# A change to a kernel

A Trainium2 kernel in Tile for eight cores. Each change is traced through the code before it is run; then its result is given, and at the end why.

## The inputs

From the reference program:

~~~python
D_MODEL = 1024
BATCH = 1
SEQ = 2048
DEPTH = 1
CHUNK = 64
Q_BLOCK = 128
MEM_LEN = 256
EPS = 1e-6
MLA_HEADS = 4
MLA_Q_RANK = 256
MLA_KV_RANK = 128
MLA_NOPE = 64
MLA_ROPE = 32
MLA_V = 128
ROPE_THETA = 10000.0
FOX_HEADS = 4
FOX_DIM = 64
CHK_HEADS = 4
CHK_DIM = 64
CHK_LEFT = 8
BAND = (CHK_LEFT + 1) * CHUNK
REL_MAX = 128
REL_SIZE = (CHUNK - 1) + REL_MAX + 1
A_WIDTH = MLA_HEADS * MLA_V
B_WIDTH = FOX_HEADS * FOX_DIM
C_WIDTH = CHK_HEADS * CHK_DIM
MIX_WIDTH = A_WIDTH + B_WIDTH + C_WIDTH
IN_SIZES = (MLA_Q_RANK, MLA_KV_RANK, MLA_ROPE,
            B_WIDTH, B_WIDTH, B_WIDTH, FOX_HEADS,
            C_WIDTH, C_WIDTH, C_WIDTH)
IN_WIDTH = sum(IN_SIZES)
IN_SPLIT_POINTS = tuple(int(v) for v in np.cumsum(IN_SIZES)[:-1])
CROSS_HEADS = 4
CROSS_DIM = 128
CROSS_WIDTH = CROSS_HEADS * CROSS_DIM
FFN_HIDDEN = ((-(-(8 * D_MODEL) // 3) + 255) // 256) * 256
kernel_name = 'hybrid_mla_fox_chunkrel_block'
_drawn_inputs = setup_float32
def setup_float32(seed: int = 0) -> dict:
    key = jax.random.key(0)
    ks = jax.random.split(key, 24)
    def nrm(k, shape, fan_in):
        return jax.random.normal(k, shape, jnp.float32) * (fan_in ** -0.5)
    def gain(k, shape):
        return 1.0 + 0.05 * jax.random.normal(k, shape, jnp.float32)
    L = DEPTH
    return {
        'x': jax.random.normal(ks[0], (BATCH, SEQ, D_MODEL), jnp.float32),
        'mem': jax.random.normal(ks[1], (BATCH, MEM_LEN, D_MODEL), jnp.float32),
        'norm_mix': gain(ks[2], (L, D_MODEL)),
        'w_in': nrm(ks[3], (L, D_MODEL, IN_WIDTH), D_MODEL),
        'q_norm': gain(ks[4], (L, MLA_Q_RANK)),
        'w_uq': nrm(ks[5], (L, MLA_Q_RANK, MLA_HEADS * (MLA_NOPE + MLA_ROPE)), MLA_Q_RANK),
        'kv_norm': gain(ks[6], (L, MLA_KV_RANK)),
        'w_ukv': nrm(ks[7], (L, MLA_KV_RANK, MLA_HEADS * (MLA_NOPE + MLA_V)), MLA_KV_RANK),
        'f_bias': jax.random.uniform(ks[8], (L, FOX_HEADS), jnp.float32, minval=1.0, maxval=4.0),
        'rel_bias': 0.3 * jax.random.normal(ks[9], (L, CHK_HEADS, REL_SIZE), jnp.float32),
        'out_norm': gain(ks[10], (L, MIX_WIDTH)),
        'w_o': nrm(ks[11], (L, MIX_WIDTH, D_MODEL), MIX_WIDTH),
        'norm_cross': gain(ks[12], (L, D_MODEL)),
        'norm_mem': gain(ks[13], (L, D_MODEL)),
        'w_cq': nrm(ks[14], (L, D_MODEL, CROSS_WIDTH), D_MODEL),
        'w_ckv': nrm(ks[15], (L, D_MODEL, 2 * CROSS_WIDTH), D_MODEL),
        'w_co': nrm(ks[16], (L, CROSS_WIDTH, D_MODEL), CROSS_WIDTH),
        'norm_ffn': gain(ks[17], (L, D_MODEL)),
        'w_gu': nrm(ks[18], (L, D_MODEL, 2 * FFN_HIDDEN), D_MODEL),
        'w_down': nrm(ks[19], (L, FFN_HIDDEN, D_MODEL), FFN_HIDDEN),
        'final_norm': gain(ks[20], (D_MODEL,)),
    }
def setup_float32(seed=0):
    import zlib
    import numpy as np
    out = dict(_drawn_inputs(seed))
    spreads = {}
    factors = {'norm_cross': 8.0, 'norm_mem': 8.0, 'norm_ffn': 8.0}
    for name, (base, spread) in spreads.items():
        noise = np.random.default_rng([zlib.crc32(name.encode()), seed]).standard_normal(out[name].shape)
        drawn = base * np.exp(spread * noise) if base else spread * noise
        out[name] = jnp.asarray(drawn.astype(out[name].dtype))
    for name, factor in factors.items():
        out[name] = (out[name] * factor).astype(out[name].dtype)
    return out
def setup_inputs():
    return {k: jnp.asarray(v).astype(jnp.bfloat16) for k, v in setup_float32(0).items()}
~~~

## The kernel

This version passes the check below. Parts that the changes do not touch are left out, as marked.

~~~python
from contextlib import ExitStack
import ml_dtypes
import numpy as np
import concourse.bass as bass
from concourse import mybir
F16, BF, F32 = mybir.dt.float16, mybir.dt.bfloat16, mybir.dt.float32
ACT = mybir.ActivationFunctionType
OP = mybir.AluOpType
AX = mybir.AxisListType.X
GROUPS = [list(range(8))]
EPS = 1e-6
NEG = -1.0e30
S = 2048
D = 1024
# ... lines 15 to 17 left out
G_MIX, G_CROSS, G_MEM, G_FFN, G_OUT, G_Q, G_KV, G_N = 0, 8, 16, 24, 32, 40, 42, 43
# ... lines 19 to 21 left out
def _constants():
# ... lines 23 to 41 left out
    masks = np.concatenate(
# ... lines 43 to 47 left out
    rope = np.stack([np.concatenate([c, c]), np.concatenate([-s, s])], axis=1).astype(np.float32)
    eye = np.eye(128, dtype=np.float16)
    cst = np.concatenate([eye, eye[:, ::-1]], axis=1)
    tri = (k <= q).astype(np.float32)
    return masks, np.ascontiguousarray(rope), np.ascontiguousarray(cst), tri
def kernel(tc, ins, outs):
# ... lines 54 to 56 left out
    masks_d = nc.inline_tensor(masks_np, name="masks_c")
    rope_d = nc.inline_tensor(rope_np, name="rope_c")
    cst_d = nc.inline_tensor(cst_np, name="cst_c")
    tri_d = nc.inline_tensor(tri_np, name="tri_c")
# ... lines 61 to 63 left out
    sel_d = nc.inline_tensor(sel_np, name="sel_c")
    ext_d = nc.dram_tensor("ext_scratch", [1024], BF)
    nc.scalar.preload_act_table_set("natural_log_exp_and_others")
    es = ExitStack()
    psum = es.enter_context(tc.psum_pool(name="psum", bufs=1))
    per = es.enter_context(tc.sbuf_pool(name="per", bufs=1, side="left"))
    turn = [0]
    def pa(name):
        return psum.tile([128, 1024], F32, name=name, tag="a", bufs=2)
    def pbank(name, tag):
        return psum.tile([128, 512], F32, name=name, tag=tag, bufs=2)
    def pb(name):
        turn[0] += 1
        return pbank(name, "bc"[turn[0] % 2])
    def pt(name):
        turn[0] += 1
        return psum.tile([128, 8, 128], F16, name=name, tag="bc"[turn[0] % 2], bufs=2)
# ... lines 81 to 162 stand in the diff
        act(ss[:], ss[:], ACT.Exp, scale=-0.5)
    def rms_block(src, dst, junk, on_act=True):
        ss = stat.tile([128, 1], F32, name="ss", bufs=4)
        if on_act:
            act(junk, src, ACT.Square, accum_out=ss[:])
        else:
# ... lines 169 to 186 stand in the diff
    w_cq = wp.tile([128, 8, 512], BF, name="w_cq")
# ... lines 188 to 197 stand in the diff
    junk = ep.tile([128, D], BF, name="junk")
    junk2 = ep.tile([128, D], BF, name="junk2")
    hn = ep.tile([128, 2, D], F16, name="hn", tag="hn")
# ... lines 201 to 216 stand in the diff
            mm(lat[:, t * 256 : t * 256 + 256], w_in[:, k, t * 128 : t * 128 + 128], hT[:, k, :], start=(first and t == 0), stop=last, skip_group_check=True)
        mm(lkf[:, 0:256], w_in[:, k, 256:384], hT[:, k, :], start=first, stop=last, skip_group_check=True)
# ... lines 219 to 225 stand in the diff
                hT[:, k, :],
                start=(first and t % 2 == 0),
# ... lines 228 to 233 stand in the diff
    uqr = ep.tile([128, 8, 32], BF, name="uqr")
    uqv = w_uq[:].rearrange("p k (h n) -> p (k h) n", h=4)
    pool.tensor_copy(uqr[:, :, 0:16], uqv[:, :, 80:96])
    pool.tensor_copy(uqr[:, :, 16:32], uqv[:, :, 64:80])
    ukn = ep.tile([128, 4, 64], BF, name="ukn")
    pool.tensor_copy(ukn[:], w_ukv[:, :, 0:64])
    mn = ep.tile([128, 2, D], F16, name="mn", tag="hn")
    for b in range(2):
        rms_block(mem_t[:, b, :], mn[:, b, :], (junk, junk2)[b][:], on_act=(b == 0))
    pool.tensor_tensor(
        strip[:], strip[:], masks[:, 512:1280].rearrange("k (u q) -> k u q", u=6), OP.add
    )
    lsq = ep.tile([128, 3, 256], BF, name="lsq")
    act(lsq[:, 0:2], lat[:].rearrange("p (t n) -> p t n", t=2), ACT.Square)
    act(lsq[:, 2], lkf[:, 0:256], ACT.Square)
    z = ep.tile([128, 2, 4], F32, name="z")
    dve.tensor_tensor(
        z[:], lkf[:, 256:264].rearrange("t (b h) -> t b h", b=2), fb[:].unsqueeze(1).to_broadcast([128, 2, 4]), OP.add
# ... lines 252 to 287 stand in the diff
    mm(lss[:, 0:256], o256[:], lsq[:, 1, :], start=False, stop=True)
    mm(lss[:, 256:512], o128[:], lsq[:, 2, :], start=True, stop=True)
    lr = ep.tile([128, 512], F32, name="lr")
    act(lr[:], lss[:], ACT.Ln, bias=eps[:])
    act(lr[:], lr[:], ACT.Exp, scale=-0.5)
    cn = ep.tile([128, 3, 256], F16, name="cn")
    for t in range(3):
        dve.scalar_tensor_tensor(
            cn[:, t, :], (lat[:, t * 256 : t * 256 + 256] if t < 2 else lkf[:, 0:256]), g[:, G_Q + t : G_Q + t + 1],
            lr[:, (t // 2) * 256 : (t // 2) * 256 + 256], OP.mult, OP.mult,
        )
    za = ep.tile([128, 2, 4], F32, name="za")
    act(za[:], z[:], ACT.Abs)
    act(za[:], za[:], ACT.Exp, scale=-1.0)
    act(za[:], za[:], ACT.Ln, bias=one[:])
    dve.tensor_scalar(z[:], z[:], 0.0, None, OP.min)
    dve.tensor_tensor(z[:], z[:], za[:], OP.subtract)
# ... lines 305 to 326 stand in the diff
    ur = pa("ur")
    for h in range(4):
        for k in range(2):
            mm(uq[0:96, h * 256 : h * 256 + 256], w_uq[:, k, h * 96 : h * 96 + 96], cn[:, k, :], start=(k == 0), stop=(k == 1))
    for h in range(4):
        for k in range(2):
            mm(ur[64:96, h * 256 : h * 256 + 256], uqr[:, k * 4 + h, :], cn[:, k, :], start=(k == 0), stop=(k == 1))
    for gp in range(2):
        kn = pb("kn")
        mm(kn[:, 0:256], ukn[:, 2 * gp : 2 * gp + 2, :].rearrange("p h n -> p (h n)"), cn[:, 2, :], start=True, stop=True)
        for zz in range(2):
            h = 2 * gp + zz
            nc.scalar.copy(
                sm[0:64, 2 * h : 2 * h + 2, 128:384],
                kn[zz * 64 : zz * 64 + 64, 0:256].unsqueeze(1).to_broadcast([64, 2, 256]),
            )
    nc.scalar.copy(sm[0:64, :, 0:128], uq[0:64, :].rearrange("d (s t) -> d s t", s=8))
    qt = ep.tile([128, 4, 256], F32, name="qt")
    q2 = ep.tile([128, 4, 256], F32, name="q2")
    dve.tensor_tensor(qt[64:96], uq[64:96, :].rearrange("d (h t) -> d h t", h=4), cosb.unsqueeze(1).to_broadcast([32, 4, 256]), OP.mult)
    dve.tensor_tensor(q2[64:96], ur[64:96, :].rearrange("d (h t) -> d h t", h=4), sinb.unsqueeze(1).to_broadcast([32, 4, 256]), OP.mult)
    pool.tensor_tensor(kt[64:96, 0, :], kt[64:96, 0, :], kt[64:96, 1, :], OP.add)
    pool.tensor_copy(sm[64:96, :, 128:384], kt[64:96, 0, :].unsqueeze(1).to_broadcast([32, 8, 256]))
    dve.tensor_tensor(
        sm[64:96, :, 0:128], qt[64:96].rearrange("d h (p t) -> d (h p) t", p=2), q2[64:96].rearrange("d h (p t) -> d (h p) t", p=2), OP.add
    )
    for b in range(2):
# ... lines 354 to 369 stand in the diff
    for b in range(2):
        for k in range(8):
            mm(mkv[:, 256 + b * 128 : 384 + b * 128], mT[:, k, b * 128 : b * 128 + 128], w_ckv[:, k, :], start=(k == 0), stop=(k == 7))
    mk1 = ep.tile([128, 256], F32, name="mk1")
    smk = ep.tile([128, 256], F16, name="smk")
    dve.tensor_scalar(mk1[:], mkv[:, 0:256], sel[:, 0:1], None, OP.mult)
    dve.scalar_tensor_tensor(smk[:], mkv[:, 256:512], sel[:, 1:2], mk1[:], OP.mult, OP.add)
    with tc.collective(replica_groups=GROUPS, shared_outs=[kvr[:]], sems=1) as cc:
        i0 = cc.remote_dma_broadcast_einops(kvr[:], smk[:], remote_sem=cc.sems[0], repeat="R p f -> S p R f")
        cc.wait_inc(cc.sems[0], i0, acquire=[kvr[:]])
    early.close()
    nc.sync.dma_start(out=w_o[:, 0:4, :], in_=ins["w_o"][0, 0:512].rearrange("(k p) n -> p k n", p=128))
    nc.sync.dma_start(out=w_o[0:64, 4:8, :], in_=ins["w_o"][0, 512:768].rearrange("(k p) n -> p k n", p=64))
    nc.sync.dma_start(out=w_o[64:128, 4:8, :], in_=ins["w_o"][0, 768:1024].rearrange("(k p) n -> p k n", p=64))
    nc.sync.dma_start(out=w_cq[:], in_=ins["w_cq"][0].rearrange("(k p) n -> p k n", p=128))
    nc.sync.dma_start(out=w_co[:], in_=ins["w_co"][0].rearrange("(k p) n -> p k n", p=128))
    la = es.enter_context(tc.sbuf_pool(name="late", bufs=1, side="left"))
    x1 = la.tile([128, 2, D], F32, name="x1")
    w_dn = la.tile([128, NF, D], BF, name="w_dn")
    gu = es.enter_context(tc.sbuf_pool(name="gu", bufs=4, side="left"))
    wdn_r = ins["w_down"][0].rearrange("(f p) n -> p f n", p=128)
    wgu_r = ins["w_gu"][0].rearrange("(k p) (s n) -> p k s n", p=128, s=2)
    def load_gu(c):
        wg = gu.tile([128, 8, 2, 256], BF, name="wg")
        for s_ in range(2):
            nc.sync.dma_start(out=wg[:, :, s_, :], in_=wgu_r[:, :, s_, c * 256 : c * 256 + 256])
        return wg
    wgs = [load_gu(c) for c in range(4)]
    for lo in range(0, NF, 4):
# ... lines 399 to 411 left out
    def max_tile(kd, qv, kv, i, r0, n, mx, slot, bias):
        def run():
            t = pbank("mxs", "c")
            mm(t[:, 0 : n * 256], qv[0:kd, i, :], kv[0:kd, r0 : r0 + n, :], start=True, stop=True)
            for c, (lh, rh) in enumerate(bias):
                if lh is not None:
                    mm(t[:, c * 128 : c * 128 + 128], lh, rh, start=False, stop=True, skip_group_check=True)
            dve.tensor_reduce(mx[:, i, slot : slot + 1], t[:, 0 : n * 256], AX, OP.max)
        return run
    def causal_max(kd, qv, kv, mask, mx):
        steps = []
        for i in range(8):
            for r0 in range(0, i + 1, 2):
                n = min(2, i + 1 - r0)
                bias = []
                if r0 + n == i + 1:
                    bias = [(None, None)] * (2 * n - 2) + [(mask[:, 0, :], ident), (mask[:, 1, :], ident)]
                steps.append(max_tile(kd, qv, kv, i, r0, n, mx, r0 // 2, bias))
        return steps
    def causal_main(kd, qv, kv, mask, scale, pv, finish):
        steps = []
        for hf in range(2):
            na = 4 * hf + 4
            hold = {}
            for a in range(na):
                i0 = max(a, 4 * hf)
                n = 4 * hf + 4 - i0
                off = (i0 - 4 * hf) * 128
                def scores(a=a, i0=i0, n=n, hf=hf, hold=hold):
                    t = pa("st").rearrange("k (j q) -> k j q", j=2)
                    for jj in range(2):
                        mm(t[:, jj, 0 : n * 128], kv[0:kd, a, jj * 128 : jj * 128 + 128], qv[0:kd, i0 : i0 + n, :], start=True, stop=True)
                        if a >= 4 * hf:
                            mm(t[:, jj, 0:128], ident, mask[:, jj, :], start=False, stop=True, skip_group_check=True)
                    p = pp.tile([128, 2, 512], F16, name="p")
                    act(p[:, :, 0 : n * 128], t[:, :, 0 : n * 128], ACT.Exp, scale=scale)
                    hold[a] = p
                def values(a=a, n=n, off=off, na=na, hf=hf, hold=hold):
                    if a == 0:
                        hold["acc"] = [pbank("acc", "b") for _ in pv(0, 0)]
                    p = hold.pop(a)
                    for jj in range(2):
                        for o, lh in zip(hold["acc"], pv(a, jj)):
                            mm(o[:, off : off + n * 128], lh, p[:, jj, 0 : n * 128], start=(a == 0 and jj == 0), stop=(a == na - 1 and jj == 1), skip_group_check=True)
                    if a == na - 1:
                        finish(hf, hold["acc"])
                steps.append((scores, values))
        return steps
    def finish_aug(dst, vlo):
        dlo = 64 - vlo
        def f(hf, acc):
            o = acc[0]
            rec = pp.tile([128, 512], F32, name="rec")
            act(rec[dlo : dlo + 64, :], o[dlo : dlo + 64, :], ACT.Ln)
            act(rec[vlo : vlo + 64, :], rec[dlo : dlo + 64, :], ACT.Exp, scale=-1.0)
            dve.tensor_tensor(
                dst[vlo : vlo + 64, hf * 4 : hf * 4 + 4, :],
                o[vlo : vlo + 64, :].rearrange("d (i t) -> d i t", i=4),
                rec[vlo : vlo + 64, :].rearrange("d (i t) -> d i t", i=4),
                OP.mult,
            )
        return f
    def finish_mla(hf, acc):
        rec = pp.tile([128, 512], F32, name="rec")
        act(rec[:], acc[1][:], ACT.Ln)
        act(rec[:], rec[:], ACT.Exp, scale=-1.0)
        dve.tensor_tensor(
            sy[:, 1, hf * 4 : hf * 4 + 4, :],
            acc[0][:].rearrange("d (i t) -> d i t", i=4),
# ... lines 481 to 488 stand in the diff
    for i in range(8):
        lo = max(0, i - 2)
# ... lines 491 to 501 stand in the diff
    dve.tensor_tensor_scan(inc[:], ones32[:, 0:16], lf[:], 0.0, OP.mult, OP.add)
    dve.tensor_copy(pre[:, 1:16], inc[:, 0:15])
    cps = pbank("cps", "c")
    mm(cps[:, 0:16], tri[:], lf[:], start=True, stop=False)
    mm(cps[:, 0:16], ones32[:], pre[:], start=False, stop=True)
    crow = at.tile([128, 16, 3], F16, name="crow")
    hi32 = at.tile([128, 16], F32, name="hi32")
    dve.memset(crow[:, :, 0:1], 8.0)
    dve.tensor_scalar(crow[:, :, 1], cps[:, 0:16], -1.0, None, OP.mult)
    dve.tensor_copy(hi32[:], crow[:, :, 1])
    dve.tensor_tensor(hi32[:], hi32[:], cps[:, 0:16], OP.add)
    dve.tensor_scalar(crow[:, :, 2], hi32[:], -1.0, None, OP.mult)
    for r in range(0, 8, 2):
# ... lines 515 to 532 stand in the diff
        n = min(3, 8 - a)
        hold = {}
# ... lines 535 to 541 stand in the diff
            hold["p"] = p
        def values():
            if a == 0:
                cacc[0] = pbank("acc", "b")
                cacc[1] = pbank("acc", "b")
            p = hold["p"]
            for jj in range(2):
                for bk in range(2):
                    lo, hi = max(a, 4 * bk), min(a + n, 4 * bk + 4)
                    if lo >= hi:
                        continue
                    mm(
                        cacc[bk][:, (lo - 4 * bk) * 128 : (hi - 4 * bk) * 128],
                        vc[:, 2 * a + jj, :],
                        p[:, jj, (lo - a) * 128 : (hi - a) * 128],
                        start=(jj == 0 and a == (0, 2)[bk]),
                        stop=(jj == 1 and a == (3, 7)[bk]),
                        skip_group_check=True,
                    )
            for bk in range(2):
                if a == (3, 7)[bk]:
                    finish_aug(sy[:, 0], 64)(bk, [cacc[bk]])
        return scores, values
    mxf = at.tile([128, 8, 4], F32, name="mxf")
    dve.memset(mxf[:], NEG)
    mxm = at.tile([128, 8, 4], F32, name="mxm")
    dve.memset(mxm[:], NEG)
    def exchange_y(part):
        with tc.collective(replica_groups=GROUPS, shared_outs=[ry[:, part]], sems=1) as cc:
            i0 = cc.remote_dma_broadcast_einops(ry[:, part], sy[:, part], remote_sem=cc.sems[0], rearrange=A2A)
            cc.wait_inc(cc.sems[0], i0, acquire=[ry[:, part]])
    yn = at.tile([128, 8, 256], F16, name="yn")
    ysq = at.tile([128, 2, 8, 128], BF, name="ysq")
    def norm_y(part, b, on_act):
        src = ry[:, part, b::2, :]
        sq = ysq[:, part, b::2, :]
        if on_act:
            act(sq, src, ACT.Square)
        else:
            dve.tensor_tensor(sq, src, src, OP.mult)
        t = pbank("yss", "c")
        for h in range(4):
            mm(t[:, 0:128], (o512 if part else obd)[:], ysq[:, part, 2 * h + b, :], start=(h == 0), stop=(h == 3))
        yr = at.tile([128, 128], F32, name="yr%d%d" % (part, b))
        act(yr[:], t[:, 0:128], ACT.Ln, bias=eps[:])
        act(yr[:], yr[:], ACT.Exp, scale=-0.5)
        for h in range(4):
            kk = (0 if part else 4) + h
            dve.scalar_tensor_tensor(
                yn[:, kk, b * 128 : b * 128 + 128], ry[:, part, 2 * h + b, :], g[:, G_OUT + kk : G_OUT + kk + 1], yr[:], OP.mult, OP.mult
# ... lines 592 to 607 stand in the diff
    fill[n_f].append(lambda: exchange_y(0))
    fill[n_m - 3].append(lambda: norm_y(0, 0, True))
    fill[n_m - 2].append(lambda: norm_y(0, 1, False))
    steps[0][0]()
    for j in range(n_m):
        if j + 1 < n_m:
            steps[j + 1][0]()
        for f in fill[j]:
            f()
        steps[j][1]()
    exchange_y(1)
    xo = [pa("xo0"), pa("xo1")]
    def proj_o(part, b):
        for h in range(4):
            kk = (0 if part else 4) + h
            for n in range(2):
                mm(
# ... lines 625 to 631 left out
    for b in range(2):
        proj_o(1, b)
        dve.tensor_tensor(x1[:, b, :], xo[b][:], x_t[:, b, :], OP.add)
    at_es.close()
    cr_es = ExitStack()
    cr = cr_es.enter_context(tc.sbuf_pool(name="cross", bufs=1, side="right"))
    cj = [cr.tile([128, D], BF, name="cj%d" % b) for b in range(2)]
    hc = [cr.tile([128, D], F16, name="hc%d" % b) for b in range(2)]
    hcT = cr.tile([128, 8, 256], F16, name="hcT")
    qc = [cr.tile([128, 4, 128], F16, name="qc%d" % b) for b in range(2)]
    pc = [cr.tile([128, 4, 256], F16, name="pc%d" % b) for b in range(2)]
    pT = [cr.tile([128, 8, 128], F16, name="pT%d" % b) for b in range(2)]
    oT = [cr.tile([128, 4, 128], F16, name="oT%d" % b) for b in range(2)]
# ... lines 645 to 651 stand in the diff
            for k in range(8):
                mm(t[:, h * 128 : h * 128 + 128], w_cq[:, k, h * 128 : h * 128 + 128], hcT[:, k, b * 128 : b * 128 + 128], start=(k == 0), stop=(k == 7))
        (nc.scalar.copy if b % 2 else dve.tensor_copy)(qc[b][:], t[:].rearrange("p (h t) -> p h t", h=4))
    for b in range(2):
        t = pa("csc")
        for h in range(4):
            mm(t[:, h * 256 : h * 256 + 256], qc[b][:, h, :], kvr[:, h, :], start=True, stop=True)
        mxx = stat.tile([128, 4], F32, name="mxx")
        dve.tensor_reduce(mxx[:], t[:].rearrange("q (h m) -> q h m", h=4), AX, OP.max, negate=True)
        dve.tensor_scalar(mxx[:], mxx[:], 128.0 ** -0.5, None, OP.mult)
        sums = stat.tile([128, 4], F32, name="sums")
        for h in range(4):
            act(pc[b][:, h, :], t[:, h * 256 : h * 256 + 256], ACT.Exp, bias=mxx[:, h : h + 1], scale=128.0 ** -0.5, accum_out=sums[:, h : h + 1])
        dve.reciprocal(sums[:], sums[:])
        for h in range(4):
            dve.tensor_scalar(pc[b][:, h, :], pc[b][:, h, :], sums[:, h : h + 1], None, OP.mult)
    for b in range(2):
        tp = pt("ctp")
        for hm in range(8):
            nc.tensor.transpose(tp[:, hm, :], pc[b][:, hm // 2, (hm % 2) * 128 : (hm % 2) * 128 + 128], ident)
        dve.tensor_copy(pT[b][:, 0:4], tp[:, 0:4])
        nc.scalar.copy(pT[b][:, 4:8], tp[:, 4:8])
        t = pb("cov")
        for h in range(4):
            for mb in range(2):
                mm(t[:, h * 128 : h * 128 + 128], kvr[:, 4 + h, mb * 128 : mb * 128 + 128], pT[b][:, 2 * h + mb, :], start=(mb == 0), stop=(mb == 1))
        (nc.scalar.copy if b % 2 else dve.tensor_copy)(oT[b][:], t[:].rearrange("p (h t) -> p h t", h=4))
        t = pa("xc")
        for h in range(4):
            for n in range(2):
                mm(t[:, n * 512 : n * 512 + 512], oT[b][:, h, :], w_co[:, h, n * 512 : n * 512 + 512], start=(h == 0), stop=(h == 3))
# ... lines 683 to 689 stand in the diff
    aT = ff.tile([128, NF, 256], BF, name="aT")
    fin = ff.tile([128, D], BF, name="fin")
    pool.dma_start(out=fin[:], in_=ins["final_norm"][:].unsqueeze(0).broadcast_to([128, D]))
    sl = es.enter_context(tc.sbuf_pool(name="sil", bufs=3, side="right"))
    for c in range(NF // 2):
        wg = wgs[c]
        for f2 in range(2):
            f = 2 * c + f2
            t = pb("gup")
            for s_ in range(2):
                for k in range(8):
                    mm(t[:, s_ * 256 : s_ * 256 + 256], wg[:, k, s_, f2 * 128 : f2 * 128 + 128], fT[:, k, :], start=(k == 0), stop=(k == 7))
            si = sl.tile([128, 256], F32, name="si")
            act(si[:], t[:, 0:256], ACT.Silu)
            dve.tensor_tensor(aT[:, f, :], si[:], t[:, 256:512], OP.mult)
        if c + 4 < NF // 2:
            wgs.append(load_gu(c + 4))
    for b in range(2):
        t = pa("dn")
        for f in range(NF):
            for n in range(2):
                mm(t[:, n * 512 : n * 512 + 512], aT[:, f, b * 128 : b * 128 + 128], w_dn[:, f, n * 512 : n * 512 + 512], start=(f == 0), stop=(f == NF - 1))
        nc.vector.tensor_tensor(x1[:, b, :], t[:], x1[:, b, :], OP.add)
        fj = ff.tile([128, D], BF, name="fj%d" % b)
        ss = stat.tile([128, 1], F32, name="fss")
        act(fj[:], x1[:, b, :], ACT.Square, accum_out=ss[:])
        nc.vector.tensor_scalar(ss[:], ss[:], 1.0 / D, EPS, OP.mult, OP.add)
        nc.gpsimd.tensor_tensor(ss[:], ss[:], mhalf[:, 0:1], OP.pow)
        so = ff.tile([128, D], BF, name="so%d" % b)
        nc.vector.scalar_tensor_tensor(so[:], x1[:, b, :], ss[:], fin[:], OP.mult, OP.mult)
        ro = ff.tile([128, 8, D], BF, name="ro%d" % b)
        with tc.collective(replica_groups=GROUPS, shared_outs=[ro[:]], sems=1) as cc:
            i0 = cc.remote_dma_broadcast_einops(ro[:], so[:], remote_sem=cc.sems[0], repeat="R p f -> S p R f")
            cc.wait_inc(cc.sems[0], i0, acquire=[ro[:]])
# ... lines 724 to 726 left out
~~~

## The check

Each version is built for the chip and then run in the instruction-level simulator with its race detector on. The run must end, and the outputs must be finite and agree with the reference within bounds. A version can fail by a data race, a semaphore race, a deadlock, NaN or inf, wrong values, a read of memory that it has not written, or a refusal by the build. The simulator fills memory that was never written with NaN and refuses most reads of bytes that still belong to an earlier tile. Tile gives a tile its slot at its first write; tiles of one tag take their slots in the order in which the code first writes them, while other ready work may be reordered; a deadlock over slots is found when the kernel is built.

## Change 1, to the kernel above

~~~diff
--- before.py
+++ after.py
@@ -81,82 +81,97 @@
     mm = nc.tensor.matmul
     act = nc.scalar.activation
     dve, pool = nc.vector, nc.gpsimd
+    wz = per.tile([128, 512], F16, name="wz")
+    dve.memset(wz[:], 0.0)
+    wps = psum.tile([128, 512], F32, name="wps", tag="b", bufs=2)
+    def busy(n, tile_):
+        for _ in range(n):
+            mm(tile_[:], wz[:, 0:128], wz[:], start=True, stop=True)
+    busy(13, wps)
     x_t = per.tile([128, 2, D], BF, name="x_t")
     xr = ins["x"][0].rearrange("(b p) d -> p b d", p=128)
-    for b in range(2):
-        nc.sync.dma_start(out=x_t[:, b, :], in_=xr[:, b, :])
+    nc.sync.dma_start(out=x_t[:, 0, :], in_=xr[:, 0, :])
     cst = per.tile([128, 256], F16, name="cst")
     nc.scalar.dma_start(out=cst[:], in_=cst_d[:, :])
     ident, flip = cst[:, 0:128], cst[:, 128:256]
-    grow = per.tile([G_N, 128], BF, name="grow")
-    for nm, o in (("norm_mix", G_MIX), ("norm_mem", G_MEM), ("q_norm", G_Q), ("kv_norm", G_KV), ("norm_cross", G_CROSS), ("norm_ffn", G_FFN)):
-        n = ins[nm].shape[1] // 128
-        pool.dma_start(out=grow[o : o + n, :], in_=ins[nm][0].rearrange("(k p) -> k p", p=128))
-    pool.dma_start(out=grow[G_OUT : G_OUT + 4, :], in_=ins["out_norm"][0, 0:512].rearrange("(k p) -> k p", p=128))
-    pool.dma_start(out=grow[G_OUT + 4 : G_OUT + 8, 0:64], in_=ins["out_norm"][0, 512:768].rearrange("(k p) -> k p", p=64))
-    pool.dma_start(out=grow[G_OUT + 4 : G_OUT + 8, 64:128], in_=ins["out_norm"][0, 768:1024].rearrange("(k p) -> k p", p=64))
+    nc.sync.dma_start(out=x_t[:, 1, :], in_=xr[:, 1, :])
+    gmr = per.tile([8, 128], BF, name="gmr")
+    nc.sync.dma_start(out=gmr[:], in_=ins["norm_mix"][0].rearrange("(k p) -> k p", p=128))
     stat = es.enter_context(tc.sbuf_pool(name="stat", bufs=2, side="left"))
     early = ExitStack()
     ep = early.enter_context(tc.sbuf_pool(name="early", bufs=1, side="left"))
     w_in = ep.tile([128, 8, 1956], BF, name="w_in")
     win_r = ins["w_in"][0].rearrange("(k p) n -> p k n", p=128)
-    for k in range(8):
+    for k in range(5):
         nc.sync.dma_start(out=w_in[:, k, :], in_=win_r[:, k, :])
-    mem_t = ep.tile([128, 2, D], BF, name="mem_t")
-    nc.sync.dma_start(out=mem_t[:], in_=ins["mem"][0].rearrange("(b p) d -> p b d", p=128))
+    pid = nc.sync.partition_id()
+    par = pid % 2
+    head = pid // 2
+    for k in range(5, 8):
+        nc.sync.dma_start(out=w_in[:, k, :], in_=win_r[:, k, :])
+    rope = per.tile([128, 2, 256], F32, name="rope")
+    nc.sync.dma_start(out=rope[64:96], in_=rope_d[:, :, bass.ds(pid * 256, 256)])
+    fb = per.tile([128, 4], BF, name="fb")
+    nc.sync.dma_start(out=fb[:], in_=ins["f_bias"][0:1, :].broadcast_to([128, 4]))
+    ext = per.tile([1, 1024], BF, name="ext")
+    nc.sync.dma_start(out=ext[:, 192:384], in_=ins["rel_bias"][0, bass.ds(head, 1), :])
+    grow = per.tile([G_N, 128], BF, name="grow")
+    dve.memset(grow[:], 0.0)
+    for nm, o in (("q_norm", G_Q), ("kv_norm", G_KV), ("norm_mem", G_MEM)):
+        n = ins[nm].shape[1] // 128
+        nc.sync.dma_start(out=grow[o : o + n, :], in_=ins[nm][0].rearrange("(k p) -> k p", p=128))
     w_uq = ep.tile([128, 2, 384], BF, name="w_uq")
     nc.sync.dma_start(out=w_uq[:], in_=ins["w_uq"][0].rearrange("(k p) n -> p k n", p=128))
     w_ukv = ep.tile([128, 4, 192], BF, name="w_ukv")
     nc.sync.dma_start(out=w_ukv[:], in_=ins["w_ukv"][0].rearrange("p (h n) -> p h n", h=4))
+    mem_t = ep.tile([128, 2, D], BF, name="mem_t")
+    nc.sync.dma_start(out=mem_t[:], in_=ins["mem"][0].rearrange("(b p) d -> p b d", p=128))
+    masks = per.tile([128, 1280], BF, name="masks")
+    nc.sync.dma_start(out=masks[:], in_=masks_d[bass.ds(par, 1), :, :].rearrange("o k n -> (o k) n"))
+    m_mla = masks[:, 0:256].rearrange("k (j q) -> k j q", j=2)
+    m_fox = masks[:, 256:512].rearrange("k (j q) -> k j q", j=2)
+    pool.tensor_scalar(ext[:, 192:384], ext[:, 192:384], 8.0, None, OP.mult)
+    pool.tensor_copy(ext[:, 0:192], ext[:, 192:193].to_broadcast([1, 192]))
+    pool.tensor_copy(ext[:, 384:1024], ext[:, 383:384].to_broadcast([1, 640]))
+    nc.sync.dma_start(out=ext_d[:].unsqueeze(0), in_=ext[:])
     w_ckv = ep.tile([128, 8, 128], BF, name="w_ckv")
     nc.sync.dma_start(out=w_ckv[:], in_=ins["w_ckv"][0].rearrange("(k p) n -> p k n", p=128))
+    sel = per.tile([128, 2], F32, name="sel")
+    nc.sync.dma_start(out=sel[:], in_=sel_d[bass.ds(pid, 1), :, :].rearrange("o k n -> (o k) n"))
+    strip = per.tile([128, 6, 128], BF, name="strip")
+    base = ext_d[:]
+    toe = bass.AP(base.tensor, par * 128, [[1, 128], [128, 6], [1, 128]])
+    nc.sync.dma_start(out=strip[:], in_=toe)
+    tri = per.tile([128, 128], F32, name="tri")
+    nc.sync.dma_start(out=tri[:], in_=tri_d[:, :])
+    for nm, o in (("norm_cross", G_CROSS), ("norm_ffn", G_FFN)):
+        n = ins[nm].shape[1] // 128
+        nc.sync.dma_start(out=grow[o : o + n, :], in_=ins[nm][0].rearrange("(k p) -> k p", p=128))
+    nc.sync.dma_start(out=grow[G_OUT : G_OUT + 4, :], in_=ins["out_norm"][0, 0:512].rearrange("(k p) -> k p", p=128))
+    nc.sync.dma_start(out=grow[G_OUT + 4 : G_OUT + 8, 0:64], in_=ins["out_norm"][0, 512:768].rearrange("(k p) -> k p", p=64))
+    nc.sync.dma_start(out=grow[G_OUT + 4 : G_OUT + 8, 64:128], in_=ins["out_norm"][0, 768:1024].rearrange("(k p) -> k p", p=64))
     eps = per.tile([128, 1], F32, name="eps")
     dve.memset(eps[:], EPS)
     one = per.tile([128, 1], F32, name="one")
     dve.memset(one[:], 1.0)
     mhalf = per.tile([128, 2], F32, name="mhalf")
     dve.memset(mhalf[:], -0.5)
-    ones16 = per.tile([128, 128], F16, name="ones16")
-    dve.memset(ones16[:], 1.0)
-    ones32 = per.tile([128, 128], F32, name="ones32")
-    dve.memset(ones32[:], 1.0)
-    o256 = per.tile([128, 128], BF, name="o256")
-    dve.memset(o256[:], 1.0 / 256)
-    o128 = per.tile([128, 128], BF, name="o128")
-    dve.memset(o128[:], 1.0 / 128)
-    o512 = per.tile([128, 128], BF, name="o512")
-    dve.memset(o512[:], 1.0 / 512)
-    obd = per.tile([128, 128], BF, name="obd")
-    dve.memset(obd[:], 0.0)
-    dve.memset(obd[0:64, 0:64], 1.0 / 256)
-    dve.memset(obd[64:128, 64:128], 1.0 / 256)
     identb = per.tile([128, 128], BF, name="identb")
     dve.tensor_copy(identb[:], ident)
-    pid = pool.partition_id()
-    par = pid % 2
-    head = pid // 2
-    fb = per.tile([128, 4], BF, name="fb")
-    pool.dma_start(out=fb[:], in_=ins["f_bias"][0:1, :].broadcast_to([128, 4]))
-    rope = per.tile([128, 2, 256], F32, name="rope")
-    pool.dma_start(out=rope[64:96], in_=rope_d[:, :, bass.ds(pid * 256, 256)])
-    sel = per.tile([128, 2], F32, name="sel")
-    pool.dma_start(out=sel[:], in_=sel_d[bass.ds(pid, 1), :, :].rearrange("o k n -> (o k) n"))
-    masks = per.tile([128, 1280], BF, name="masks")
-    pool.dma_start(out=masks[:], in_=masks_d[bass.ds(par, 1), :, :].rearrange("o k n -> (o k) n"))
-    m_mla = masks[:, 0:256].rearrange("k (j q) -> k j q", j=2)
-    m_fox = masks[:, 256:512].rearrange("k (j q) -> k j q", j=2)
-    tri = per.tile([128, 128], F32, name="tri")
-    pool.dma_start(out=tri[:], in_=tri_d[:, :])
-    ext = per.tile([1, 1024], BF, name="ext")
-    pool.dma_start(out=ext[:, 192:384], in_=ins["rel_bias"][0, bass.ds(head, 1), :])
-    pool.tensor_scalar(ext[:, 192:384], ext[:, 192:384], 8.0, None, OP.mult)
-    pool.tensor_copy(ext[:, 0:192], ext[:, 192:193].to_broadcast([1, 192]))
-    pool.tensor_copy(ext[:, 384:1024], ext[:, 383:384].to_broadcast([1, 640]))
-    pool.dma_start(out=ext_d[:].unsqueeze(0), in_=ext[:])
-    strip = per.tile([128, 6, 128], BF, name="strip")
-    base = ext_d[:]
-    toe = bass.AP(base.tensor, par * 128, [[1, 128], [128, 6], [1, 128]])
-    pool.dma_start(out=strip[:], in_=toe)
+    ones16 = per.tile([128, 128], F16, name="ones16")
+    pool.memset(ones16[:], 1.0)
+    ones32 = per.tile([128, 128], F32, name="ones32")
+    pool.memset(ones32[:], 1.0)
+    o256 = per.tile([128, 128], BF, name="o256")
+    pool.memset(o256[:], 1.0 / 256)
+    o128 = per.tile([128, 128], BF, name="o128")
+    pool.memset(o128[:], 1.0 / 128)
+    o512 = per.tile([128, 128], BF, name="o512")
+    pool.memset(o512[:], 1.0 / 512)
+    obd = per.tile([128, 128], BF, name="obd")
+    pool.memset(obd[:], 0.0)
+    pool.memset(obd[0:64, 0:64], 1.0 / 256)
+    pool.memset(obd[64:128, 64:128], 1.0 / 256)
     g = per.tile([128, G_N], F32, name="g")
     def rstd_of(ss):
         act(ss[:], ss[:], ACT.Ln, bias=eps[:], scale=1.0 / D)
@@ -169,18 +184,18 @@
             dve.scalar_tensor_tensor(junk, src, 1.0, src, OP.mult, OP.mult, accum_out=ss[:])
         rstd_of(ss)
         dve.tensor_scalar(dst, src, ss[:], None, OP.mult)
-    def transpose_block(src, dst, goff, b):
+    def transpose_block(src, dst, gain, b):
         tp = pt("tp")
         for k in range(8):
             nc.tensor.transpose(tp[:, k, :], src[:, k * 128 : (k + 1) * 128], ident)
         dve.tensor_tensor(
             dst[:, 0:5, b * 128 : (b + 1) * 128],
             tp[:, 0:5, :],
-            g[:, goff : goff + 5].unsqueeze(2).to_broadcast([128, 5, 128]),
+            gain[:, 0:5].unsqueeze(2).to_broadcast([128, 5, 128]),
             OP.mult,
         )
         for k in range(5, 8):
-            nc.scalar.mul(dst[:, k, b * 128 : (b + 1) * 128], tp[:, k, :], g[:, goff + k : goff + k + 1])
+            nc.scalar.mul(dst[:, k, b * 128 : (b + 1) * 128], tp[:, k, :], gain[:, k : k + 1])
     wp_es = ExitStack()
     wp = wp_es.enter_context(tc.sbuf_pool(name="wp", bufs=1, side="right"))
     w_o = wp.tile([128, 8, D], BF, name="w_o")
@@ -188,10 +203,20 @@
     w_co = wp.tile([128, 4, D], BF, name="w_co")
     at_es = ExitStack()
     at = at_es.enter_context(tc.sbuf_pool(name="attn", bufs=1, side="right"))
-    ra = at.tile([128, 8, 768], F16, name="ra")
-    rv = at.tile([128, 8, 260], F16, name="rv")
+    rc = at.tile([128, 8, 384], F16, name="rc")
+    rf = at.tile([128, 8, 384], F16, name="rf")
+    rv = [at.tile([128, 8, 130], F16, name="rv%d" % b) for b in range(2)]
     rm = at.tile([128, 8, 384], F16, name="rm")
-    rmv = at.tile([128, 8, 256], F16, name="rmv")
+    rmv = [at.tile([128, 8, 128], F16, name="rmv%d" % b) for b in range(2)]
+    for t, lo in ((rc, 64), (rf, 64), (rm, 96)):
+        pool.memset(t[lo:128], 8.0)
+        pool.memset(t[lo:128, :, 0:128], 0.0)
+    pool.memset(rf[64:67, :, 0:128], 8.0)
+    pool.memset(rf[64:65, :, 0:128], 0.0)
+    vf = at.tile([128, 16, 128], F16, name="vf")
+    vc = at.tile([128, 16, 128], F16, name="vc")
+    pool.memset(vf[:, :, 64:128], 1.0)
+    pool.memset(vc[:, :, 0:64], 1.0)
     sy = at.tile([128, 2, 8, 128], F16, name="sy")
     ry = at.tile([128, 2, 8, 128], F16, name="ry")
     kvr = per.tile([128, 8, 256], F16, name="kvr")
@@ -201,16 +226,18 @@
     rms_block(x_t[:, 0, :], hn[:, 0, :], junk[:])
     rms_block(x_t[:, 1, :], hn[:, 1, :], junk2[:], on_act=False)
     gps = psum.tile([128, 64], BF, name="gps", tag="c", bufs=2)
-    nc.tensor.transpose(gps[:, 0:G_N], grow[:], identb[0:G_N, 0:G_N])
-    dve.tensor_copy(g[:], gps[:, 0:G_N])
+    nc.tensor.transpose(gps[:, 0:8], gmr[:], identb[0:8, 0:8])
+    gm = per.tile([128, 8], F32, name="gm")
+    dve.tensor_copy(gm[:], gps[:, 0:8])
     hT = ep.tile([128, 8, 256], F16, name="hT")
     for b in range(2):
-        transpose_block(hn[:, b, :], hT, G_MIX, b)
+        transpose_block(hn[:, b, :], hT, gm, b)
     krp = pbank("krp", "b")
     lat = pbank("lat", "c")
     lkf = pbank("lkf", "b")
     qk = [pa("qk0"), pa("qk1")]
     starts = (FQ, FQ + 128, FK, FK + 128, CQ, CQ + 128, CK, CK + 128)
+    order = (4, 5, 6, 7, 0, 1, 2, 3)
     for k in range(8):
         first, last = k == 0, k == 7
         for t in range(2):
@@ -219,7 +246,7 @@
         for b in range(2):
             mm(lkf[:, 256 + b * 4 : 260 + b * 4], hT[:, k, b * 128 : b * 128 + 128], w_in[:, k, FL : FL + 4], start=False, stop=last, skip_group_check=True)
         mm(krp[64:96, 0:256], w_in[:, k, 384:416], hT[:, k, :], start=first, stop=last, skip_group_check=True)
-        for t in range(8):
+        for t in order:
             mm(
                 qk[t // 4][:, (t % 4) * 256 : (t % 4 + 1) * 256],
                 w_in[:, k, starts[t] : starts[t] + 128],
@@ -228,6 +255,9 @@
                 stop=last,
                 skip_group_check=True,
             )
+    gps2 = psum.tile([128, 64], BF, name="gps2", tag="c", bufs=2)
+    nc.tensor.transpose(gps2[:, 0:G_N], grow[:], identb[0:G_N, 0:G_N])
+    dve.tensor_copy(g[:], gps2[:, 0:G_N])
     wrot = ep.tile([128, 8, 32], BF, name="wrot")
     pool.tensor_copy(wrot[:, :, 0:16], w_in[:, :, 400:416])
     pool.tensor_copy(wrot[:, :, 16:32], w_in[:, :, 384:400])
@@ -252,36 +282,34 @@
     )
     for k in range(8):
         mm(krp[64:96, 256:512], wrot[:, k, :], hT[:, k, :], start=False, stop=(k == 7), skip_group_check=True)
-    sa = ep.tile([128, 8, 768], F16, name="sa")
-    sv = ep.tile([128, 8, 260], F16, name="sv")
+    sc = ep.tile([128, 8, 384], F16, name="sc")
+    sf = ep.tile([128, 8, 384], F16, name="sf")
+    sv = [ep.tile([128, 8, 130], F16, name="sv%d" % b) for b in range(2)]
     def evac_v(b, v):
+        cp = (nc.scalar.copy, dve.tensor_copy)[b]
         for br in range(2):
             src = v[:, br * 256 : br * 256 + 256].rearrange("t (h d) -> t h d", h=4)
-            o = br * 128 + b * 64
-            for p in range(2):
-                (dve.tensor_copy if p else nc.scalar.copy)(sv[:, p::2, o : o + 64], src)
+            cp(
+                sv[b][:, :, br * 64 : br * 64 + 64].rearrange("t (h p) d -> t h p d", p=2),
+                src.unsqueeze(2).to_broadcast([128, 4, 2, 64]),
+            )
     def proj_v(b, v):
         for k in range(8):
             lh = hT[:, k, b * 128 : (b + 1) * 128]
             mm(v[:, 0:256], lh, w_in[:, k, FV : FV + 256], start=(k == 0), stop=(k == 7), skip_group_check=True)
             mm(v[:, 256:512], lh, w_in[:, k, CV : CV + 256], start=False, stop=(k == 7), skip_group_check=True)
-    def evac_qk(br):
+    def evac_qk(br, dst, cp):
         for hp in range(2):
             for zz in range(2):
                 h = 2 * hp + zz
                 src = qk[br][zz * 64 : zz * 64 + 64, hp * 256 : hp * 256 + 256]
-                dve.tensor_copy(
-                    sa[0:64, 2 * h : 2 * h + 2, br * 128 : br * 128 + 128], src.rearrange("d (p t) -> d p t", p=2)
-                )
+                cp(dst[0:64, 2 * h : 2 * h + 2, 0:128], src.rearrange("d (p t) -> d p t", p=2))
                 src = qk[br][zz * 64 : zz * 64 + 64, 512 + hp * 256 : 512 + hp * 256 + 256]
-                nc.scalar.copy(
-                    sa[0:64, 2 * h : 2 * h + 2, 256 + br * 256 : 512 + br * 256],
-                    src.unsqueeze(1).to_broadcast([64, 2, 256]),
-                )
+                cp(dst[0:64, 2 * h : 2 * h + 2, 128:384], src.unsqueeze(1).to_broadcast([64, 2, 256]))
     kt = ep.tile([128, 2, 256], F32, name="kt")
     v0 = pbank("v0", "c")
     proj_v(0, v0)
-    evac_qk(0)
+    evac_qk(1, sc, dve.tensor_copy)
     dve.tensor_tensor(kt[64:96], krp[64:96, :].rearrange("d (r t) -> d r t", r=2), rope[64:96], OP.mult)
     lss = pbank("lss", "b")
     mm(lss[:, 0:256], o256[:], lsq[:, 0, :], start=True, stop=False)
@@ -305,22 +333,24 @@
     zhi = ep.tile([128, 2, 4], F16, name="zhi")
     dve.tensor_copy(zhi[:], z[:])
     dve.tensor_tensor(z[:], z[:], zhi[:], OP.subtract)
-    for p in range(2):
-        dve.tensor_copy(sv[:, p::2, 256:258], zhi[:].rearrange("t b h -> t h b"))
-        dve.tensor_copy(sv[:, p::2, 258:260], z[:].rearrange("t b h -> t h b"))
     v1 = pbank("v1", "c")
     proj_v(1, v1)
-    evac_qk(1)
+    evac_qk(0, sf, nc.scalar.copy)
     evac_v(0, v0)
     evac_v(1, v1)
+    for b in range(2):
+        cp = (nc.scalar.copy, dve.tensor_copy)[b]
+        for w, src in ((0, zhi), (1, z)):
+            cp(sv[b][:, :, 128 + w : 129 + w].rearrange("t (h p) o -> t h p o", p=2), src[:, b, :].unsqueeze(2).unsqueeze(3).to_broadcast([128, 4, 2, 1]))
     A2A = "R P S F -> S P R F"
-    with tc.collective(replica_groups=GROUPS, shared_outs=[ra[0:64], rv[:]], sems=2) as cc:
-        i0 = cc.remote_dma_broadcast_einops(ra[0:64], sa[0:64], remote_sem=cc.sems[0], rearrange=A2A)
-        i1 = cc.remote_dma_broadcast_einops(rv[:], sv[:], remote_sem=cc.sems[1], rearrange=A2A)
-        cc.wait_inc(cc.sems[0], i0, acquire=[ra[0:64]])
-        cc.wait_inc(cc.sems[1], i1, acquire=[rv[:]])
+    def all_to_all(pairs):
+        with tc.collective(replica_groups=GROUPS, shared_outs=[d for d, _ in pairs], sems=len(pairs)) as cc:
+            inc_ = [cc.remote_dma_broadcast_einops(d, s_, remote_sem=cc.sems[j], rearrange=A2A) for j, (d, s_) in enumerate(pairs)]
+            for j, (d, _) in enumerate(pairs):
+                cc.wait_inc(cc.sems[j], inc_[j], acquire=[d])
+    all_to_all([(rc[0:64], sc[0:64]), (rf[0:64], sf[0:64]), (rv[0][:], sv[0][:]), (rv[1][:], sv[1][:])])
     sm = ep.tile([128, 8, 384], F16, name="sm")
-    smv = ep.tile([128, 8, 256], F16, name="smv")
+    smv = [ep.tile([128, 8, 128], F16, name="smv%d" % b) for b in range(2)]
     cosb = rope[64:96, 0, :]
     sinb = rope[64:96, 1, :]
     uq = pa("uq")
@@ -354,16 +384,13 @@
         mv = pb("mv")
         mm(mv[:], cn[:, 2, b * 128 : b * 128 + 128], w_ukv[:, :, 64:192], start=True, stop=True)
         src = mv[:].rearrange("t (h d) -> t h d", h=4)
-        for p in range(2):
-            (dve.tensor_copy if p else nc.scalar.copy)(smv[:, p::2, b * 128 : b * 128 + 128], src)
-    with tc.collective(replica_groups=GROUPS, shared_outs=[rm[0:96], rmv[:]], sems=2) as cc:
-        i0 = cc.remote_dma_broadcast_einops(rm[0:96], sm[0:96], remote_sem=cc.sems[0], rearrange=A2A)
-        i1 = cc.remote_dma_broadcast_einops(rmv[:], smv[:], remote_sem=cc.sems[1], rearrange=A2A)
-        cc.wait_inc(cc.sems[0], i0, acquire=[rm[0:96]])
-        cc.wait_inc(cc.sems[1], i1, acquire=[rmv[:]])
+        (nc.scalar.copy, dve.tensor_copy)[b](
+            smv[b][:].rearrange("t (h p) d -> t h p d", p=2), src.unsqueeze(2).to_broadcast([128, 4, 2, 128])
+        )
+    all_to_all([(rm[0:96], sm[0:96]), (rmv[0][:], smv[0][:]), (rmv[1][:], smv[1][:])])
     mT = ep.tile([128, 8, 256], F16, name="mT")
     for b in range(2):
-        transpose_block(mn[:, b, :], mT, G_MEM, b)
+        transpose_block(mn[:, b, :], mT, g[:, G_MEM : G_MEM + 8], b)
     mkv = pb("mkv")
     for k in range(8):
         mm(mkv[:, 0:256], w_ckv[:, k, :], mT[:, k, :], start=(k == 0), stop=(k == 7))
@@ -481,8 +508,8 @@
             rec[:].rearrange("d (i t) -> d i t", i=4),
             OP.mult,
         )
-    cqv, ckv = ra[:, :, 128:256], ra[:, :, 512:768]
-    fqv, fkv = ra[:, :, 0:128], ra[:, :, 256:512]
+    cqv, ckv = rc[:, :, 0:128], rc[:, :, 128:384]
+    fqv, fkv = rf[:, :, 0:128], rf[:, :, 128:384]
     mqv, mkv_ = rm[:, :, 0:128], rm[:, :, 128:384]
     mxc = at.tile([128, 8, 2], F32, name="mxc")
     dve.memset(mxc[:], NEG)
@@ -491,11 +518,11 @@
         for s_, r0 in enumerate(range(lo, i + 1, 2)):
             n = min(2, i + 1 - r0)
             bias = [(strip[:, 2 * i + 1 - (2 * r0 + j), :], flip) for j in range(2 * n)]
-            max_tile(64, cqv, ckv, i, r0, n, mxc, s_, bias)()
-    dve.memset(ra[64:65, :, 512:768], 8.0)
+            max_tile(128, cqv, ckv, i, r0, n, mxc, s_, bias)()
     shift_rows(cqv, 64, mxc, "c")
     lf = at.tile([128, 16], F32, name="lf")
-    dve.tensor_tensor(lf[:].rearrange("t (r b) -> t r b", b=2), rv[:, :, 256:258], rv[:, :, 258:260], OP.add)
+    for b in range(2):
+        dve.tensor_tensor(lf[:, b::2], rv[b][:, :, 128], rv[b][:, :, 129], OP.add)
     inc = at.tile([128, 16], F32, name="inc")
     pre = at.tile([128, 16], F32, name="pre")
     dve.memset(pre[:], 0.0)
@@ -515,18 +542,11 @@
         t = pbank("crt", "c")
         for j in range(4):
             mm(t[64:67, j * 128 : j * 128 + 128], crow[:, 2 * r + j, :], ident, start=True, stop=True)
-        nc.scalar.copy(ra[64:67, r : r + 2, 256:512], t[64:67, :].rearrange("o (r t) -> o r t", r=2))
-    dve.memset(ra[64:67, :, 0:128], 8.0)
-    dve.memset(ra[64:65, :, 0:128], 0.0)
-    dve.memset(rm[96:97, :, 128:384], 8.0)
-    vf = at.tile([128, 16, 128], F16, name="vf")
-    vc = at.tile([128, 16, 128], F16, name="vc")
-    pool.memset(vf[:, :, 64:128], 1.0)
-    pool.memset(vc[:, :, 0:64], 1.0)
-    for b in range(2):
-        pool.tensor_copy(vc[:, b::2, 64:128], rv[:, :, 128 + b * 64 : 192 + b * 64])
-    for b in range(2):
-        pool.tensor_copy(vf[:, b::2, 0:64], rv[:, :, b * 64 : b * 64 + 64])
+        nc.scalar.copy(rf[64:67, r : r + 2, 128:384], t[64:67, :].rearrange("o (r t) -> o r t", r=2))
+    for b in range(2):
+        pool.tensor_copy(vc[:, b::2, 64:128], rv[b][:, :, 64:128])
+    for b in range(2):
+        pool.tensor_copy(vf[:, b::2, 0:64], rv[b][:, :, 0:64])
     strip_v = strip[:].rearrange("k (t w) q -> k w t q", w=2)
     cacc = {}
     def chunk_step(a):
@@ -535,7 +555,7 @@
         def scores():
             t = pa("st").rearrange("k (j q) -> k j q", j=2)
             for jj in range(2):
-                mm(t[:, jj, 0 : n * 128], ckv[0:65, a, jj * 128 : jj * 128 + 128], cqv[0:65, a : a + n, :], start=True, stop=False)
+                mm(t[:, jj, 0 : n * 128], ckv[:, a, jj * 128 : jj * 128 + 128], cqv[:, a : a + n, :], start=True, stop=False)
                 mm(t[:, jj, 0 : n * 128], flip, strip_v[:, 1 - jj, 0:n, :], start=False, stop=True)
             p = pp.tile([128, 2, 512], F16, name="p")
             act(p[:, :, 0 : n * 128], t[:, :, 0 : n * 128], ACT.Exp, scale=0.125)
@@ -592,16 +612,16 @@
             )
     steps = [chunk_step(a) for a in range(8)]
     n_c = len(steps)
-    steps += causal_main(67, fqv, fkv, m_fox, 0.125, lambda a, jj: [vf[:, 2 * a + jj, :]], finish_aug(sy[:, 0], 0))
+    steps += causal_main(128, fqv, fkv, m_fox, 0.125, lambda a, jj: [vf[:, 2 * a + jj, :]], finish_aug(sy[:, 0], 0))
     n_f = len(steps)
-    steps += causal_main(97, mqv, mkv_, m_mla, 96.0 ** -0.5, lambda a, jj: [rmv[:, a, jj * 128 : jj * 128 + 128], ones16[:]], finish_mla)
+    steps += causal_main(128, mqv, mkv_, m_mla, 96.0 ** -0.5, lambda a, jj: [rmv[jj][:, a, :], ones16[:]], finish_mla)
     n_m = len(steps)
     fill = [[] for _ in range(n_m)]
-    fm = causal_max(67, fqv, fkv, m_fox, mxf)
+    fm = causal_max(128, fqv, fkv, m_fox, mxf)
     for j, f in enumerate(fm):
         fill[j * (n_c - 2) // len(fm)].append(f)
     fill[n_c - 2].append(lambda: shift_rows(fqv, 64, mxf, "f"))
-    mmx = causal_max(96, mqv, mkv_, m_mla, mxm)
+    mmx = causal_max(128, mqv, mkv_, m_mla, mxm)
     for j, f in enumerate(mmx):
         fill[n_c - 1 + j * (n_f - n_c - 1) // len(mmx)].append(f)
     fill[n_f - 2].append(lambda: shift_rows(mqv, 96, mxm, "m"))
@@ -645,7 +665,7 @@
     fT = la.tile([128, 8, 256], F16, name="fT")
     for b in range(2):
         rms_block(x1[:, b, :], hc[b][:], cj[b][:])
-        transpose_block(hc[b], hcT, G_CROSS, b)
+        transpose_block(hc[b], hcT, g[:, G_CROSS : G_CROSS + 8], b)
     for b in range(2):
         t = pb("qcp")
         for h in range(4):
@@ -683,7 +703,7 @@
         dve.tensor_tensor(x1[:, b, :], t[:], x1[:, b, :], OP.add)
         rms_block(x1[:, b, :], hc[b][:], cj[b][:])
     for b in range(2):
-        transpose_block(hc[b], fT, G_FFN, b)
+        transpose_block(hc[b], fT, g[:, G_FFN : G_FFN + 8], b)
     cr_es.close()
     wp_es.close()
     ff = es.enter_context(tc.sbuf_pool(name="ffn", bufs=1, side="right"))
~~~

### Trace

1. The diff, in order.
 - Head: adds `wz` and PSUM `wps` (tag "b") with 13 matmuls.
 - Loads: move from the Pool queue to sync, and `partition_id` moves with them. Adds `gmr`; `grow` gets a memset.
 - Constants: `ones16` to `obd` are filled by Pool.
 - `transpose_block`: takes a gain operand instead of an offset.
 - Receive tiles: `ra` becomes `rc`, `rf`; `rv`, `rmv` become pairs. Rows 64 or 96 upward are preset, and `vf`, `vc` move up.
 - PSUM: `gps` shrinks and `gps2` (tag "c") is new. The qk order becomes 4..7, 0..3.
 - Send tiles: `sc`, `sf`, `sv[b]`, `smv[b]`, through `all_to_all` with 4 and then 3 semaphores.
 - Attention: contraction heights 64/65/67/96/97 all become 128.

2. Warm-up. `dve.memset(wz[:], 0.0)` precedes `mm(tile_[:], wz[:, 0:128], wz[:], ...)`. The output is 512 fp32, one bank, and every matmul has `start=True`. Nothing reads `wps`. Trips 1, 7 and 13 are identical writes from one engine, so the operands are written and legal.

3. Does `wps` upset tag "b"? `pt` raises `turn` to 1 (tag "c") and 2 (tag "b"). Tag "b" order is `wps`, tp for b=1, then `lkf` and `krp` (the loop writes `lkf` first), then `lss`. `lkf` and `krp` need `wps` and that tp released; the last accessors are warm-up matmul 13 and the gain multiplies, both earlier in the code. `lss` needs one of `krp` and `lkf`; the last reader of `krp`, `dve.tensor_tensor(kt[64:96], krp[64:96, :]...`, stands just above it. There is no cycle.

4. Tag "c" gains `gps2`. Order: `gps`, tp for b=0, `lat`, `gps2`, `v0`, `v1`. `gps2` needs the tp slot, released by `transpose_block`. `v0` needs `gps2`, released by `dve.tensor_copy(g[:], gps2[:, 0:G_N])`. `v1` needs one of `lat` and `v0`; the last readers of `lat` are the `cn` ops, which need `g` and `lr`, and `lr` comes from `lss` and `lsq`. All are coded before `proj_v(1, v1)`, and none needs `v1`. Could the `gps2` transpose stall PE for ever? It waits for every `grow` DMA on sync. Before those, sync waits for DVE's early memset, Pool's `ext` ops, the `ext_d` store and earlier DMAs, none of which needs PE. That closes it.

5. Does `grow` hold every row? The memset covers all 43. Loads cover 40..41, 42, 16..23, 8..15, 24..31, 32..35, and 36..39 in two halves. Rows 0..7 stay zero, so a G_MIX reader of `g` would fail; the only mix user now passes `gm`. `gm` comes from `gps[:, 0:8]`, the transpose of `gmr` [8,128] with `identb[0:8, 0:8]`. `identb` is copied from `ident` before that. The other calls pass `g[:, G_MEM : G_MEM + 8]`, G_CROSS and G_FFN, indexed 0..7 inside.

6. DMAs moved to sync. The Trainium skill's DMA page gives casting DMAs to GpSimd only, so does any cast? Norms, `f_bias` and `rel_bias` are bf16 into BF tiles; `rope` and `tri` are float32 into F32; `ext_d` is BF to BF. The dtypes of `masks_np` and `sel_np` are on lines left out and cannot be settled here. `ml_dtypes` has no printed use, which fits a bf16 `masks`. No printed line shows a cast.

7. Registers: `pid = nc.sync.partition_id()`; `pid*256`, `head`, `par` and `par * 128` all feed sync DMAs. No printed Pool DMA uses them any longer.

8. The `ext` chain: load 192:384, three Pool ops, store to `ext_d`, then the strip load from `ext_d` at `par*128`. Queue position would not order the strip read after the store, since one queue does not order a DMA's read after an earlier DMA's write. The order must come from the DRAM dependency on `ext_d`, which Tile's access history records as RAW; the load goes through `base.tensor`, the same tensor. The largest offset is 128+127+640+127 = 1022, below 1024.

9. Preset rows. Loop: `(rc, 64), (rf, 64), (rm, 96)` sets 8.0 above the start row, then 0.0 in columns 0:128. So q rows are 0 and k rows 8.0.
 - `rc`: the max at height 128 adds 0·8. After `shift_rows` writes row 64, rows 65..127 still add 0. k row 64 is 8.0, as the removed `dve.memset(ra[64:65, :, 512:768], 8.0)` made it.
 - `rf`: q row 64 is 0 and rows 65..66 are 8.0; k rows 64..66 come from the `crt` copy into `rf[64:67, r : r + 2, 128:384]`, and rows 67..127 have q=0.
 - `rm`: k row 96 is 8.0, q row 96 is 0 until the shift, and rows 97..127 add 0.
 Rows 0:64 and 0:96 come from the exchange, so all 128 rows are written before the first read.

10. Can those memsets race with peers' writes? The shared outs are `rc[0:64]`, `rf[0:64]`, `rm[0:96]`; the memsets touch other partitions. `rv` and `rmv` have no local writes. The start partitions are 64 and 96.

11. qk order. t=4 has `start=(first and t % 2 == 0)` true and opens bank 0 of `qk1`; t=5 finds the bits clear and overwrites. t=6/7, 0/1 and 2/3 behave alike. The even member always precedes the odd one, as the PSUM page's shared-bank idiom requires. First writes become `qk1`, `qk0`; `uq` and `ur` then wait for `evac_qk(1...)` and `evac_qk(0...)`, both coded earlier.

12. Evacuation. starts[4..7] are CQ and CK, so `evac_qk(1, sc, ...)` is chunk data, and `evac_qk(0, sf, ...)` is fox. q goes to columns 0:128 at slots 2h, 2h+1 and k to 128:384; this matches `cqv`, `ckv`, `fqv`, `fkv`. The copies have one PSUM input, run on DVE and ACT, and write SBUF.

13. `sv[b]`: "t (h p) d" puts destination 2h+p, the same as the old `p::2`. br=0 fills 0:64 (FV), br=1 fills 64:128 (CV). Columns 128 and 129 take `zhi` and the residual `z`, shaped [128,4,2,1] on both sides. All 130 columns are written. Receiver: `vf` takes 0:64, `vc` 64:128, and `lf[:, b::2]` sums 128 and 129, giving index 2r+b as before.

14. `smv[b]`: all 8 slots by 128 are written from `mv`, [128,4,2,128]. `rmv[jj][:, a, :]` equals the old `rmv[:, a, jj*128...]`.

15. `all_to_all`: j runs 0..3, then 0..2. Each pair has its own `cc.sems[j]`, its own count `inc_[j]`, and `acquire=[d]`. No semaphore serves two transfers, so no wait can be met by another transfer's increments. The sources are complete before the call in code order.

16. `vf`, `vc`: ones sit in columns 64:128 of `vf` and 0:64 of `vc`; the copies fill the other halves. The later blocks' reads are unchanged. Constants on Pool go to SBUF only, which is legal.

17. Space: `rc`+`rf` equals `ra` (12288 bytes), and `rv`, `rmv`, `sc`/`sf`, `sv`, `smv` keep their totals. `vf` and `vc` stay in the same single-buffered pool. New are `wz` 1024, `gmr` 256 and `gm` 32 bytes. Growth is small.

18. Weighing. No certain fault stands. The riskiest new access is the 128-row read of `rc`, `rf` and `rm`, closed by `pool.memset(t[lo:128], 8.0)` with `pool.memset(t[lo:128, :, 0:128], 0.0)`. Residual risk lies in the unseen dtypes of step 6 and in the strip ordering of step 8. The forecast is that the version should pass.

Verdict before the run: it passes the check (chance of passing: 83 in 100).

### Result

The version passed the check.

## Why change 1 passed

A near version read memory that it had not written, or went out of bounds:

~~~text
concourse.bass_interp.WorkerFailure: Worker process crashed during simulation: 5 (exit code 1), 7 (exit code 1)
Worker 5 raised RuntimeError: Attempt to read data for sbuf tensor sv0_430 (id: 66) accessed memory that's partially uninitialized
(The other workers' errors are in this exception's `raised`, and on stderr.)
~~~

From that version to this one:

~~~diff
--- before.py
+++ after.py
@@ -206,5 +206,5 @@
     rc = at.tile([128, 8, 384], F16, name="rc")
     rf = at.tile([128, 8, 384], F16, name="rf")
-    rv = [at.tile([128, 8, 132], F16, name="rv%d" % b) for b in range(2)]
+    rv = [at.tile([128, 8, 130], F16, name="rv%d" % b) for b in range(2)]
     rm = at.tile([128, 8, 384], F16, name="rm")
     rmv = [at.tile([128, 8, 128], F16, name="rmv%d" % b) for b in range(2)]
@@ -285,5 +285,5 @@
     sc = ep.tile([128, 8, 384], F16, name="sc")
     sf = ep.tile([128, 8, 384], F16, name="sf")
-    sv = [ep.tile([128, 8, 132], F16, name="sv%d" % b) for b in range(2)]
+    sv = [ep.tile([128, 8, 130], F16, name="sv%d" % b) for b in range(2)]
     def evac_v(b, v):
         cp = (nc.scalar.copy, dve.tensor_copy)[b]
@@ -341,5 +341,5 @@
     for b in range(2):
         cp = (nc.scalar.copy, dve.tensor_copy)[b]
-        for w, src in ((0, zhi), (2, z)):
+        for w, src in ((0, zhi), (1, z)):
             cp(sv[b][:, :, 128 + w : 129 + w].rearrange("t (h p) o -> t h p o", p=2), src[:, b, :].unsqueeze(2).unsqueeze(3).to_broadcast([128, 4, 2, 1]))
     A2A = "R P S F -> S P R F"
@@ -523,5 +523,5 @@
     lf = at.tile([128, 16], F32, name="lf")
     for b in range(2):
-        dve.tensor_tensor(lf[:, b::2], rv[b][:, :, 128], rv[b][:, :, 130], OP.add)
+        dve.tensor_tensor(lf[:, b::2], rv[b][:, :, 128], rv[b][:, :, 129], OP.add)
     inc = at.tile([128, 16], F32, name="inc")
     pre = at.tile([128, 16], F32, name="pre")
~~~

The tightest place is the resized send tile. `all_to_all` sends `sv[b][:]` whole, so every column of every slot is read by the broadcast and must have been written first.

In this version `sv` is [128, 8, 130]. `evac_v` writes 0:64 (br=0) and 64:128 (br=1) in all 8 slots. The loop `for w, src in ((0, zhi), (1, z))` writes 128 and 129. That makes 64 + 64 + 1 + 1 = 130, with no gap. The receiver adds `rv[b][:, :, 128]` and `rv[b][:, :, 129]`.

The near version declared 132 columns and used `((0, zhi), (2, z))`, writing 128 and 130. Columns 129 and 131 of each slot had no writer, yet the whole tile was sent. Its message fits: `sv0_430` "accessed memory that's partially uninitialized". The message does not name the reading instruction; the broadcast of `sv[0][:]` is the only printed reader. Past column 127 its receiver's code reads only 128 and 130, so the gap columns would have been carried but never used.

The rule, that a read of unwritten bytes such as this broadcast's is refused, comes from the stated check and the message. The other new whole-height reads, `rc`, `rf` and `rm` at 128 rows, rest on `pool.memset(t[lo:128], 8.0)` and the zeroing of columns 0:128. What a chip would do is not run.

The trace in hindsight. Step 13 decided it: "All 130 columns are written" recounts as 64 + 64 + 2, the very property the near version lacked. Step 18 instead ranked the 128-row reads as riskiest; their closure in step 9 holds.

One false item, in step 1: "`gps` shrinks". The tile is still `psum.tile([128, 64], BF, ...)`; only the columns used fall from 43 to 8. Nothing later rests on it.

Step 6 rested on left-out lines for the dtypes of `masks_np` and `sel_np`. The pass shows that the build accepted these loads on sync. The pass also shows that the detector reported no race for step 8's strip load through `ext_d`. The first is a result of the build, the second of the simulator.

To carry over. When a send tile is split or resized and then sent whole, add up the columns its writers fill in each slot and compare the sum with the declared width, padding columns included.
